# Two-layer network with RWKV-style, latent-attention and gated-recurrent mixing, and feed-forward

A Trainium2 kernel in Tile, and a series of changes to it. Each change is traced through the code, then its result is given.

Dense products run on the tensor engine as three float32r matmuls over high and low parts, which `split` makes for the weights that `wload` streams in. In the first layer `a_mats` forms the scores of each chunk in PSUM, copies them under mask `rw` into the zeroed `A_all`, and copies two unmasked 32 by 32 diagonal blocks of each into `sc5`. The vector engine transposes those to `u` and forward-substitutes inside 16 by 16 blocks of `f`; matmuls with the masked, farther entries and three correction steps extend the result to the 64 by 64 inverses in `Rm`. `chain` and `finish` then walk eight chunks with `A4`, `Rm` and `uv`. Tagged pools hand out slots at a tile's first write and take them back after its last access, and the tracked accesses order the engines.

## The inputs

The reference program's inputs, by name, type and shape:

~~~text
x: float32 [1, 512, 1024]
c: float32 [1, 1024]
positions: int32 [1, 512]
ada_w: float32 [2, 1024, 6144]
ada_b: float32 [2, 6144]
norm_mix: float32 [2, 1024]
norm_ffn: float32 [2, 1024]
w_in_even: float32 [1, 1024, 2464]
mla_q_norm: float32 [1, 384]
mla_w_uq: float32 [1, 384, 768]
mla_kv_norm: float32 [1, 256]
mla_w_ukv: float32 [1, 256, 1024]
rwkv_mu: float32 [1, 1792]
rwkv_w0: float32 [1, 512]
rwkv_w2: float32 [1, 64, 512]
rwkv_a0: float32 [1, 512]
rwkv_a2: float32 [1, 64, 512]
rwkv_g2: float32 [1, 128, 512]
rwkv_k_k: float32 [1, 512]
rwkv_k_a: float32 [1, 512]
rwkv_r_k: float32 [1, 8, 64]
rwkv_ln_w: float32 [1, 512]
rwkv_ln_b: float32 [1, 512]
w_out_even: float32 [1, 1024, 1024]
w_in_odd: float32 [1, 1024, 4096]
hg_lb_logits: float32 [2, 1024]
hg_out_norm: float32 [1, 128]
w_out_odd: float32 [1, 1024, 1024]
ffn_w_gate: float32 [2, 1024, 2816]
ffn_w_up: float32 [2, 1024, 2816]
ffn_w_down: float32 [2, 2816, 1024]
final_norm: float32 [1024]
~~~

## The kernel

This version passes the check below. Parts that the changes do not touch are left out, as marked.

~~~python
from contextlib import ExitStack
from itertools import cycle
import numpy as np
import concourse.bass as bass
import concourse.tile as tile
from concourse import mybir
F32 = mybir.dt.float32
F32R = mybir.dt.float32r
I32 = mybir.dt.int32
NX = 2
MJ, MK = 2, 1
HEAD_OUT = (1, 2, 2, 3)
ADA_A = [1, 2, 1, 0]
ADA_H = [1, 3, 2, 2, 5, 2, 1, 4]
BF16 = mybir.dt.bfloat16
U8 = mybir.dt.uint8
AF = mybir.ActivationFunctionType
ALU = mybir.AluOpType
AX = mybir.AxisListType
PSUM = bass.MemoryType.PSUM
P = 128
T = 512
D = 1024
KT = 8
NB = 4
HID = 2816
HT = 22
C_DEC = float(np.exp(-0.5))
EPS = 1e-6
SCALE = 96.0 ** -0.5
NEG = -1.0e30
TWO_PI = 6.283185307179586
PI2_A = 6.28125
MAGIC = 12582912.0
def _cut(v, bits):
    m, e = np.frexp(v)
    return float(np.ldexp(np.floor(m * 2.0 ** bits), e - bits))
PI2_B = _cut(TWO_PI - PI2_A, 11)
PI2_C = float(np.float32(TWO_PI - PI2_A - PI2_B))
INV_FREQ = np.array([
# ... lines 41 to 44 left out
class Cols:
    def __init__(self):
        self.at, self.n = {}, 0
    def add(self, name, n):
        self.at[name] = (self.n, n)
        self.n += n
PRM = Cols()
for _n, _k in (("ada_b", 96), ("norm_mix", 16), ("norm_ffn", 16), ("final_norm", 8),
               ("q_norm", 3), ("kv_norm", 2), ("mu", 14), ("w0", 4), ("a0", 4), ("k_k", 4),
               ("k_a", 4), ("r_k", 4), ("ln_b", 4), ("ln_w", 4), ("lb", 16), ("out_norm", 1)):
    PRM.add(_n, _k)
CST = Cols()
for _n, _k in (("ident", 128), ("cent", 128), ("BB", 128), ("B2", 2), ("invf", 1), ("phase", 1)):
    CST.add(_n, _k)
MSK = Cols()
for _n, _k in (("rw", 256), ("hg", 80), ("diag", 32)):
    MSK.add(_n, _k)
def _const_arrays():
    c = np.zeros((P, CST.n), np.float32)
    m = np.zeros((P, MSK.n), np.float32)
    i = np.arange(P)
    def put(a, cols, name, v):
        o, n = cols.at[name]
        a[:, o:o + n] = v
    put(c, CST, "ident", np.eye(P))
    causal = np.where(np.arange(T)[None] <= i[:, None] + 3 * P, 0.0, NEG).astype(np.float32)
    put(c, CST, "BB", i[:, None] // 64 == i[None] // 64)
    put(c, CST, "cent", np.eye(P) - (i[:, None] // 64 == i[None] // 64) / 64.0)
    e = (i[:64, None] % 32 == i[None] % 32).astype(np.float32)
    put(c, CST, "B2", np.stack([i < 64, i >= 64], 1))
    f = np.concatenate([INV_FREQ, INV_FREQ, -INV_FREQ, INV_FREQ])
    put(c, CST, "invf", np.concatenate([f, f])[:, None])
    ph = np.concatenate([np.full(32, np.pi / 2), np.zeros(32)])
    put(c, CST, "phase", np.concatenate([ph, ph])[:, None])
    s, t = i[:, None] % 64, i[None] % 64
    far = (s < t) & (s // 16 != t // 16)
    low = np.where(i[:, None] < 64, s < t, far)
    even = np.where(i[None] < 64, s <= t, low)
    low = np.where(i[:, None] < 64, far, s < t)
    odd = np.where(i[None] < 64, low, s <= t)
    put(m, MSK, "rw", np.concatenate([even, odd], 1))
    s = i[:, None]
    lv = []
    s, j = s % 32, np.arange(32)
    for b in (1, 2, 4, 8, 16):
        tr = j[(j // b) % 2 == 1][None]
        lv.append((s // b + 1 == tr // b) & ((s // b) % 2 == 0))
    put(m, MSK, "hg", np.concatenate(lv, 1))
    put(m, MSK, "diag", s == j[None])
    return c, m, e, causal
def _build(tc, I, out, dbg=None):
    nc = tc.nc
    with ExitStack() as ctx:
        _body(ctx, tc, nc, I, out, dbg or {})
def _body(ctx, tc, nc, I, out, dbg):
    V, S_, G, TE = nc.vector, nc.scalar, nc.gpsimd, nc.tensor
    cnt = [0]
    def nm(s):
        cnt[0] += 1
        return f"{s}_{cnt[0]}"
    def pools(stack, *specs, space=None):
        def make(bufs, n=T, dt=F32):
            tag = nm("p")
            kw = {"space": space} if space else {}
            pool = stack.enter_context(tc.tile_pool(name=tag, bufs=bufs, **kw))
            return lambda d=None: pool.tile([P, n], d or dt, tag=tag, name=nm("t"))
        return [make(*sp) if isinstance(sp, tuple) else make(sp) for sp in specs]
    cp = ctx.enter_context(tc.tile_pool(name="cp", bufs=1))
    WR, WH, WL = pools(ctx, (2, 1024), (2, 1024, F32R), (2, 1024, F32R))
    tp = ctx.enter_context(tc.tile_pool(name="tp", bufs=8))
    X_, = pools(ctx, 8)
    TB = {1: 4, 2: 4, 4: 8, 8: 6}
    def t_(n, dt=F32, own=""):
        return tp.tile([P, n], dt, tag=f"t{n}{own}", name=nm("t"), bufs=4 if own else TB[n])
    def dump(name, ap):
        if name in dbg:
            nc.sync.dma_start(out=dbg[name], in_=ap)
    def load(pool, name, n, dt=F32):
        t = pool.tile([P, n], dt, name="c_" + name)
        nc.sync.dma_start(out=t, in_=I[name])
        return t
    cond = cp.tile([P, D], F32, name="cond")
# ... lines 127 to 131 left out
    cst = cp.tile([P, CST.n], F32, name="cst")
    nc.sync.dma_start(out=cst[:, :P], in_=I["cst"][:, :P])
    ones, means = cp.tile([P, 1], F32, name="ones"), cp.tile([P, 2], F32, name="means")
# ... lines 135 to 137 left out
    msk = cp.tile([P, MSK.n], U8, name="msk")
    def pr(name, j=0, n=1):
        o, _ = PRM.at[name]
        return prm[:, o + j:o + j + n]
    def cs_(name):
        o, n = CST.at[name]
        return cst[:, o:o + n]
    def mk(name, j=0, n=None):
        o, w = MSK.at[name]
        return msk[:, o + j:o + j + (n or w)]
    ident = cs_("ident")
    blk = lambda b: slice(b * P, (b + 1) * P)
    c4 = lambda t: t.rearrange("p (c t) -> p c t", c=4)
    c8 = lambda t: t.rearrange("p (c t) -> p c t", c=8)
    def split(raw, hi, lo, n=T):
        S_.copy(hi[:, :n], raw[:, :n])
        V.tensor_tensor(out=lo[:, :n], in0=raw[:, :n], in1=hi[:, :n].bitcast(F32), op=ALU.subtract)
    wsets, wnext = [(WR, WH, WL)], [0]
    def wload(ap, n, keep=False):
        wnext[0] += 1
        R, H, L = wsets[wnext[0] % len(wsets)]
        raw = R()
        nc.sync.dma_start(out=raw[:, :n], in_=ap)
        hi, lo = H(), L()
        split(raw, hi, lo, n)
        return (hi, lo, raw) if keep else (hi, lo)
    def mm3(ps, w, offs, xs, first=True, last=True):
        n = len(offs)
        hi, lo = w
        for q, o in enumerate(offs):
            xh, xl = xs[q]
            a, b = hi[:, o:o + P], lo[:, o:o + P]
            TE.matmul(ps, a, xh, start=first and q == 0, stop=False)
            TE.matmul(ps, b, xh, start=False, stop=False)
            TE.matmul(ps, a, xl, start=False, stop=last and q == n - 1)
    OFF = [k * P for k in range(KT)]
    early = []
    def dense(PA, ap, xs):
        w = early.pop(0) if early else wload(ap, len(xs) * P)
        ps = PA()
        mm3(ps, w, OFF[:len(xs)], xs)
        return ps
# ... lines 180 to 199 left out
    def transpose4(ps, src):
        for b in range(NB):
            TE.transpose(ps[:, blk(b)], src[:, blk(b)], ident)
    class Stats:
        def __init__(self, n, alloc):
            self.n, self.alloc, self.acc, self.last = n, alloc, None, None
        def close(self):
            V.tensor_tensor(out=self.acc, in0=self.acc, in1=self.last, op=ALU.add)
            self.last = None
        def add(self, x):
            if self.acc is None:
                self.acc = self.last
            elif self.last is not None:
                V.tensor_tensor(out=self.acc, in0=self.acc, in1=self.last, op=ALU.add)
            self.last = self.alloc()
            S_.activation(self.last, x, AF.Square)
        def end(self, PB):
            ps = PB()
            ts = [t for t in (self.acc, self.last) if t is not None]
            for t in ts:
                for b in range(NB):
                    TE.matmul(ps[:, b:b + 1], t[:, blk(b)], ones, start=t is ts[0] and b == 0,
                              stop=t is ts[-1] and b == NB - 1)
            return rsqrt(ps[:, :NB], NB, 1.0 / self.n, EPS)
    def token_bc(y, PB):
        ps = PB()
        for b in range(NB):
            TE.matmul(ps[:, blk(b)], y[:, b:b + 1].to_broadcast([P, P]), ident, start=b == 0, stop=b == NB - 1)
        return ps
    S_.activation(cond[0:1], cond[0:1], AF.Silu)
    half_b = cp.tile([P, 96], F32, name="half_b")
    V.tensor_single_scalar(out=half_b, in_=pr("ada_b", 0, 96), scalar=0.5, op=ALU.mult)
    mods = [cp.tile([P, 48], F32, name=f"mod{l}") for l in range(2)]
    gA = [[cp.tile([P, KT], F32, name=f"gA{l}{s}") for s in range(2)] for l in range(2)]
    def ada(l, j, alloc):
# ... lines 235 to 244 left out
        if q == 1:
            S_.activation(mod, a[:, 0:1], AF.Identity, bias=pr("ada_b", i))
        else:
            S_.activation(a, a, AF.Identity, bias=half_b[:, i:i + 1], accum_out=mod)
        for s, name, o in ((0, "norm_mix", 8), (1, "norm_ffn", 32)):
            if o <= j < o + 8:
                g = pr(name, 8 * l + j - o)
                S_.activation(gA[l][s][:, j - o:j - o + 1], mod, AF.Identity, scale=g, bias=g)
    def mod_tile(l, s, k, rb, M_, H_):
        sh = 24 * s + k
        u = M_()
        V.scalar_tensor_tensor(out=u, in0=xT[k], scalar=gA[l][s][:, k:k + 1], in1=rb, op0=ALU.mult, op1=ALU.mult)
        b = mods[l][:, sh:sh + 1]
        hi, lo = H_(), H_()
        S_.activation(hi, u, AF.Identity, bias=b)
        V.scalar_tensor_tensor(out=lo, in0=u, scalar=b, in1=hi.bitcast(F32), op0=ALU.add, op1=ALU.subtract)
        return hi, lo
    def norm_h(l, s, y, M_, H_, PB):
        rb = token_bc(y, PB)
        return [mod_tile(l, s, k, rb, M_, H_) for k in range(KT)]
    def residual(ps, k, gate, stats):
        V.scalar_tensor_tensor(out=xT[k], in0=ps, scalar=gate, in1=xT[k], op0=ALU.mult, op1=ALU.add)
        if stats:
            stats.add(xT[k])
    def ahead(l, s, ap, nxt, xg, ps, bp, rb):
        hi, lo, raw = wload(ap, D, keep=True)
        for k in range(KT):
            mm3(ps, (hi, lo), [k * P], [xg[k]], first=k == 0, last=k == KT - 1)
# ... lines 273 to 275 left out
        b = t_(1, own="b")
        S_.copy(b, bp[:, 0:1])
        early.extend(wload(n, D) for n in nxt)
        def end():
            w = WR()
            t, rbs = w[:, :T], w[:, T:]
            S_.copy(rbs, rb)
            V.tensor_tensor(out=t, in0=ps, in1=rbs, op=ALU.mult)
            return t, b, rbs
        return end
    def scaled(l, s, k, alloc):
        g = gA[l][s][:, k:k + 1]
        hi, lo = alloc(), alloc()
        S_.activation(hi, xT[k], AF.Copy, scale=g)
        V.scalar_tensor_tensor(out=lo, in0=xT[k], scalar=g, in1=hi.bitcast(F32), op0=ALU.mult, op1=ALU.subtract)
        return hi, lo
    def ffn(l, rb, first, extra=(), nxt=None):
        with ExitStack() as st:
            M_, A_, AD = pools(st, 8, (22, T, F32R), (2, 1024))
            PA = lambda: next(banks)()
            todo = list(extra)
            due = [0.0]
            def more(n):
                due[0] += n
                while todo and due[0] >= 1:
                    due[0] -= 1
                    ada(*todo.pop(0), AD)
# ... lines 303 to 307 left out
            for half in range(2):
                acts = []
                for j in range(half * nh, half * nh + nh):
                    sg = M_()
                    if j == 0:
                        S_.activation(sg, first[0], AF.Silu, bias=first[1])
                    else:
                        S_.activation(sg, dense(PA, I[f"fg{l}"][j], hs), AF.Silu)
                    V.tensor_tensor(out=sg, in0=dense(PA, I[f"fu{l}"][j], hs), in1=sg, op=ALU.mult)
                    hi, lo = A_(), A_()
                    split(sg, hi, lo)
                    acts.append((hi, lo))
                    more(MJ)
                for k in range(KT):
# ... lines 322 to 326 left out
                    if half and nxt is not None:
                        xg.append(scaled(l + 1, 0, k, H_))
                    more(MK)
            rb = token_bc(stats.end(PB), PB)
            return rb, ahead(l + 1, 0, nxt[0], nxt[1:], xg, PA(), PB(), rb) if nxt is not None else None
    later = iter(range(16, 40))
    def gates(n, alloc):
        for _ in range(n):
            ada(0, next(later), alloc)
    with ExitStack() as l0:
        AB, RP, M_ = pools(l0, (1, 8 * 1024), 21, 20)
        HR = lambda: M_(F32R)
        lp = l0.enter_context(tc.tile_pool(name="lp", bufs=1))
        yh = [None] * KT
        pairs = [None] * 4
        e_all = lp.tile([P, 32], F32, name="e_all")
        bv = [lp.tile([P, T], F32, name=f"bv{p}") for p in range(4)]
        causal = lp.tile([P, T], BF16, name="causal")
        trig = lp.tile([P, T], F32, name="trig")
        onesr = trig[0:1, :P]
        V.memset(onesr, 1.0)
        with ExitStack() as st:
            PC, = pools(st, 2, space=PSUM)
            for q in range(2):
                ps, cq = PC(), cond[:, q * T:(q + 1) * T]
                TE.matmul(ps, onesr, cq[0:1], start=True, stop=True)
                (V.tensor_copy if q else S_.copy)(cq, ps)
        A_all = AB()
        A5 = A_all.rearrange("p (e g w q f) -> p e g w q f", e=2, g=4, w=2, q=4)
        A4 = [A5[:, :, c // 2, c % 2] for c in range(8)]
        chunk = lambda t, c: t[c // 4][:, (c // 2 % 2) * 256 + (c % 2) * P:(c // 2 % 2) * 256 + (c % 2) * P + P]
        SCA, = pools(l0, (1, 1024))
        with ExitStack() as ph:
            RT, = pools(ph, 9)
            pp = ph.enter_context(tc.tile_pool(name="pp", bufs=1))
            omu = pp.tile([P, 14], F32, name="omu")
            V.tensor_scalar(out=omu, in0=pr("mu", 0, 14), scalar1=-1.0, scalar2=1.0, op0=ALU.mult, op1=ALU.add)
            oka = pp.tile([P, 4], F32, name="oka")
            V.tensor_scalar(out=oka, in0=pr("k_a", 0, 4), scalar1=-1.0, scalar2=1.0, op0=ALU.mult, op1=ALU.add)
            G.memset(A_all, 0.0)
            rst = pp.tile([P, T], F32, name="rst")
            G.memset(rst, 1.0)
            G.memset(c8(rst)[:, :, 0:1], 0.0)
            def shifted(j, ps, alloc):
                o = alloc()
                S_.activation(o, ps, AF.Copy, scale=omu[:, j:j + 1])
                V.scalar_tensor_tensor(out=o[:, 1:], in0=ps[:, :T - 1], scalar=pr("mu", j), in1=o[:, 1:],
                                       op0=ALU.mult, op1=ALU.add)
                return o
            hs = []
            with ExitStack() as st:
                PA, PP = pools(st, 6, 2, space=PSUM)
# ... lines 379 to 384 left out
                for k in range(KT):
                    ada(0, 8 + k, RP)
                    ada(0, k, RP)
                    hs.append(mod_tile(0, 0, k, rb, M_, HR))
                    w = wload(I["win0a"][k], 768)
                    for j in range(6):
                        mm3(ps6[j], w, [j * P], [hs[k]], first=k == 0, last=k == KT - 1)
                pre = {j: shifted(j, ps6[j], RT if j == 0 else RP if j in (1, 4) else X_) for j in (5, 4, 0, 2, 3, 1)}
            PS, PT, PO = pools(l0, 2, 1, 1, space=PSUM)
            PP, PA1, PA2 = pools(ph, 1, 1, 2, space=PSUM)
            banks = cycle((PA2, PA2, PA1))
            PA = lambda: next(banks)()
# ... lines 397 to 407 left out
            def rw_prep(p, d, wa):
                k, r, v = d["k"], d["r"], d["v"]
                zw = PT()
                TE.matmul(zw, w2a2[0:64, blk(p)], wa[0:64], start=True, stop=True)
                sw = RT()
                S_.activation(sw, zw, AF.Sigmoid, bias=pr("w0", p))
                za = PO()
                TE.matmul(za, w2a2[64:128, blk(p)], wa[64:128], start=True, stop=True)
                a = RT()
                S_.activation(a, za, AF.Sigmoid, bias=pr("a0", p))
                cs = RT()
                S_.activation(cs, k, AF.Square, scale=pr("k_k", p))
                ss = PP()
                for b in range(NB):
# ... lines 422 to 426 left out
                transpose4(rb, cs)
                kk = RT()
                V.scalar_tensor_tensor(out=kk, in0=k, scalar=pr("k_k", p), in1=rb, op0=ALU.mult, op1=ALU.mult)
                pi = RT()
                V.tensor_tensor_scan(pi, rst, sw, 0.0, ALU.mult, ALU.add)
                mid = t_(8)
                V.tensor_copy(mid.unsqueeze(2), c8(pi)[:, :, 31:32])
                V.tensor_tensor(out=c8(pi), in0=c8(pi), in1=mid.unsqueeze(2).to_broadcast([P, 8, 64]),
                                op=ALU.subtract)
                pw = sw
                S_.activation(pw, pi, AF.Exp, scale=-C_DEC)
                S_.activation(pi, pi, AF.Exp, scale=C_DEC)
                pm, pn = t_(8), t_(8)
                S_.activation(pm, mid, AF.Exp, scale=C_DEC)
                S_.activation(pn, mid, AF.Exp, scale=-C_DEC)
                V.tensor_tensor(out=e_all[:, 8 * p:8 * p + 7].unsqueeze(2), in0=c8(pw)[:, 0:7, 63:64],
                                in1=pn[:, 1:8].unsqueeze(2), op=ALU.mult)
                k2 = cs
                V.tensor_scalar(out=k2, in0=a, scalar1=pr("k_a", p), scalar2=oka[:, p:p + 1],
                                op0=ALU.mult, op1=ALU.add)
                V.tensor_tensor(out=k2, in0=k2, in1=k, op=ALU.mult)
                rk = k
                V.scalar_tensor_tensor(out=rk, in0=r, scalar=pr("r_k", p), in1=k2, op0=ALU.mult, op1=ALU.mult)
                yield
                bp = PP()
                TE.matmul(bp, cs_("BB"), rk, start=True, stop=True)
                V.tensor_tensor(out=bv[p], in0=bp, in1=v, op=ALU.mult)
                S_.activation(bv[p], bv[p], AF.Identity, bias=pr("ln_b", p))
                ar, bk = [RP(), RP()], [RP(), RP()]
                g2v = lambda t, q: t[:, 256 * q:256 * q + 256].rearrange("p (g t) -> p g t", g=2)
                g4v = lambda t, q: t[:, 256 * q:256 * q + 256].rearrange("p (g w t) -> p g w t", g=2, w=2)
                inner = lambda t: t.rearrange("p (g x) -> p g x", g=2)[:, :, 64:192]
                inner4 = lambda t: t.rearrange("p (g w t) -> p g w t", g=2, w=4)[:, :, 1:3, :]
                outer = lambda t: t.rearrange("p (g w t) -> p g w t", g=2, w=4)[:, :, 0:4:3, :]
                for q in range(2):
                    V.tensor_tensor(out=inner(ar[q])[:, :, 1:], in0=g2v(kk, q)[:, :, 1:],
                                    in1=g2v(pw, q)[:, :, :P - 1], op=ALU.mult)
                    V.tensor_tensor(out=inner4(ar[q])[:, :, :, 0:1], in0=g4v(kk, q)[:, :, :, 0:1],
# ... lines 465 to 468 left out
                for q in range(2):
                    V.tensor_tensor(out=inner(bk[q]), in0=g2v(kk, q), in1=g2v(pi, q), op=ALU.mult)
                    V.tensor_tensor(out=outer(bk[q]), in0=g4v(k2, q), in1=g4v(pi, q), op=ALU.mult)
                pairs[p] = dict(ar=ar, bk=bk, v=v)
            sc = SCA()
            sc5 = sc.rearrange("p (j g h) -> p g h j", j=32, g=4)
            def a_mats(p):
                for hp in range(2):
                    rows = slice(64 * hp, 64 * hp + 64)
                    for w in range(2):
                        ps = (PT, PO)[w]()
                        for g in range(4):
                            c = 2 * g + w
                            TE.matmul(ps[:, blk(g)], chunk(pairs[p]["bk"], c)[rows], chunk(pairs[p]["ar"], c)[rows],
                                      start=g == 0, stop=g == 3)
                        dst = A5[:, hp, :, w, p]
                        V.copy_predicated(dst, mk("rw", P * w, P).unsqueeze(1).to_broadcast([P, 4, P]), c4(ps))
                        o = 64 - 64 * w
                        for b in range(2):
                            rr = slice(o + 32 * b, o + 32 * b + 32)
                            S_.copy(sc5[rr, :, 4 * hp + p], c4(ps)[rr, :, o + 32 * b:o + 32 * b + 32])
            proj = lambda j, alloc: pre[j] if j < 6 else shifted(j, dense(PA, I["win0"][j - 6], hs), alloc)
            wa = proj(0, RT)
            S_.activation(wa[0:64], wa[0:64], AF.Tanh)
            todo = iter(())
            for p in range(4):
                d = {}
                d["k"] = proj(2 + 3 * p, X_)
                next(todo, None)
                d["r"] = proj(3 + 3 * p, X_)
                for _ in todo:
                    pass
                if p:
                    a_mats(p - 1)
                d["v"] = proj(4 + 3 * p, RP)
                if p == 0:
                    sg = proj(1, RP)
                    S_.activation(sg, sg, AF.Sigmoid)
                todo = rw_prep(p, d, wa)
                next(todo)
                gates(ADA_A[p], RP)
            for _ in todo:
                pass
            a_mats(3)
        with ExitStack() as ph:
            RM, = pools(ph, 4)
            Rm = []
            with ExitStack() as st:
                SC, XI = pools(st, (2, 1024), 4)
                tmp_, = pools(st, (2, P))
                PG, = pools(st, 4, space=PSUM)
                u, f = SC(), SC()
                V.transpose(u, sc)
                G.memset(f, 0.0)
                G.memset(f[:, 0:1024:33], 1.0)
                def at(t, row, col, *dims):
                    return bass.AP(tensor=t.tensor, offset=t.offset + 32 * row + col,
                                   ap=[list(t.ap[0])] + [list(d) for d in dims])
                for s in range(15):
                    n, m = 15 - s, s + 1
                    d = tmp_()[:, :2 * n * m].rearrange("p (b t m) -> p b t m", b=2, t=n)
                    V.tensor_tensor(out=d, in0=at(u, s + 1, s, (528, 2), (32, n), (0, m)),
                                    in1=at(f, s, 0, (528, 2), (0, n), (1, m)), op=ALU.mult)
                    rows = at(f, s + 1, 0, (528, 2), (32, n), (1, m))
                    V.tensor_tensor(out=rows, in0=rows, in1=d, op=ALU.add)
                rc, tn = SCA(), SC()
                V.transpose(tn, f.rearrange("p (t m) -> p m t", t=32))
                V.transpose(rc, f)
                blocks = lambda t, g: t.rearrange("p (j g h) -> p g h j", j=32, g=4)[:, g]
                h64 = lambda h: slice(64 * h, 64 * h + 64)
                rs, es = [], []
                for g in range(4):
                    r = RM()
                    G.memset(r, 0.0)
                    r3 = r.rearrange("p (h t) -> p h t", h=8)
                    for o in (0, 64):
                        S_.copy(r3[o:o + 32, :, 0:32], blocks(rc, g)[o:o + 32])
                        S_.copy(r3[o + 32:o + 64, :, 32:64], blocks(rc, g)[o + 32:o + 64])
                    rs.append(r)
                    Rm.append(r3)
                    if g % 2 == 0:
                        eb = [PG(), PG()]
                    for h in range(8):
                        for b in range(2):
                            for o in (0, 64):
                                rows = slice(o + 32 * b, o + 32 * b + 32)
                                TE.matmul(eb[b][o:o + 64, 256 * (g % 2) + 32 * h:256 * (g % 2) + 32 * h + 32],
                                          A4[2 * g + 1 - o // 64][rows, h // 4, h % 4, o:o + 64],
                                          blocks(tn, g)[rows, h], start=True, stop=True,
                                          tile_position=(o + 32 * b, o))
                    if g % 2:
                        es.append(SC())
                        for b in range(2):
                            S_.copy(es[-1].rearrange("p (x b j) -> p x b j", b=2, j=32)[:, :, b],
                                    eb[b].rearrange("p (x j) -> p x j", j=32))
                for g in range(4):
                    e, x, r = es[g // 2], rs[g], rs[g]
                    for i in range(3):
                        xp = PG()
                        for h in range(8):
                            for o in (0, 64):
                                TE.matmul(xp[o:o + 64, h64(h)], e[o:o + 64, 512 * (g % 2) + 64 * h:512 * (g % 2) + 64 * h + 64],
                                          x[o:o + 64, h64(h)],
                                          start=True, stop=True, tile_position=(o, o))
                        x = XI() if i < 2 else r
                        V.tensor_tensor(out=x, in0=xp, in1=r, op=ALU.add)
            with ExitStack() as st:
                XS, YS, YN, UV, BN, SN = pools(st, 1, 2, 1, 3, 2, (2, 256))
                PX, PU, PT_ = pools(st, 2, 1, 1, space=PSUM)
                sb = SCA()
                G.memset(sb, 0.0)
                sbd = [sb[:, 512 * i:512 * i + 512] for i in range(2)]
                bd = lambda t, q: t.rearrange("p (q v) -> p q v", q=4)[64 * q:64 * q + 64, :, 64 * q:64 * q + 64]
                for p in range(4):
                    yh[4 + p] = (RP(F32R), RP(F32R))
                def natural(g):
                    ps = PT_()
                    for p in range(4):
                        TE.matmul(ps[:, blk(p)], pairs[p]["v"][:, blk(g)], cs_("cent"), start=p == 0, stop=p == 3)
                    ev, od = UV(), UV()
                    S_.copy(ev[0:64], ps[0:64])
                    S_.copy(od[64:128], ps[64:128])
                    G.memset(ev[64:128], 0.0)
                    G.memset(od[0:64], 0.0)
                    return ev, od
                h64 = lambda h: slice(64 * h, 64 * h + 64)
                e3 = e_all.rearrange("p (q c) -> p q c", q=4)
                state = [None]
                def chain(c, uv, bn):
                    w = c % 2
                    o, yo = (0, 64) if w else (64, 0)
                    orow = slice(o, o + 64)
                    ps = PX()
                    if c:
# ... lines 603 to 605 left out
                    for h in range(8):
                        TE.matmul(ps[orow, h64(h)], A4[c][:, h % 2, h // 2, orow], uv[:, h64(h)],
                                  start=c == 0 and h == 0, stop=h == 7, tile_position=(0, o))
                    xs = XS()
                    S_.copy(xs[orow], ps[orow])
                    ups = PU()
                    for h in range(8):
                        TE.matmul(ups[orow, h64(h)], Rm[c // 2][orow, (h % 2) * 4 + h // 2], xs[orow, h64(h)],
                                  start=h == 0, stop=h == 7, tile_position=(o, o))
                    V.tensor_copy(uv[orow], ups[orow])
                    if c < 7:
                        sps = PU()
                        for h in range(8):
                            TE.matmul(sps[64 * (h % 2):64 * (h % 2) + 64, h64(h // 2)], bn[:, h64(h)], uv[:, h64(h)],
                                      start=h < 2, stop=h >= 6, tile_position=(0, 64 * (h % 2)))
                        ec = e3[:, :, c:c + 1].to_broadcast([P, 4, 64])
                        q4 = lambda t: t.rearrange("p (q v) -> p q v", q=4)
                        new = sbd[(c + 1) % 2]
                        t = sps[:, :256]
# ... lines 625 to 627 left out
                        for q in range(2):
                            rows = slice(64 * q, 64 * q + 64)
                            V.tensor_tensor(out=bd(new, q), in0=q4(t)[rows], in1=ec[rows], op=ALU.mult)
                        if c < 6:
                            state[0] = SN()
                            V.tensor_tensor(out=q4(state[0]), in0=q4(t), in1=ec, op=ALU.mult)
                    return ps, yo
                def finish(c, uv, xy, yo, ys):
                    yrow = slice(yo, yo + 64)
                    for h in range(8):
                        TE.matmul(xy[yrow, h64(h)], A4[c][:, h % 2, h // 2, yrow], uv[:, h64(h)],
                                  start=c == 0 and h == 0, stop=h == 7, tile_position=(0, yo))
                    S_.copy(ys[yrow], xy[yrow])
                def group_norm(g, ys):
                    b8 = lambda t: t.unsqueeze(2).to_broadcast([P, 8, 64])
                    sq = YN()
                    S_.activation(sq, ys, AF.Square)
                    var = t_(8)
                    V.tensor_reduce(out=var, in_=c8(sq), axis=AX.X, op=ALU.add)
                    rs = rsqrt(var, 8, 1.0 / 64, 64e-5)
                    V.tensor_tensor(out=c8(ys), in0=c8(ys), in1=b8(rs), op=ALU.mult)
                    ps = PT_()
                    transpose4(ps, ys)
                    yf = YN()
                    for p in range(4):
                        V.scalar_tensor_tensor(out=yf[:, blk(p)], in0=ps[:, blk(p)], scalar=pr("ln_w", p),
                                               in1=bv[p][:, blk(g)], op0=ALU.mult, op1=ALU.add)
                    ps = PT_()
# ... lines 656 to 658 left out
                    for p in range(4):
                        hi, lo = yh[4 + p]
                        S_.copy(hi[:, blk(g)], yf[:, blk(p)])
                        V.tensor_tensor(out=lo[:, blk(g)], in0=yf[:, blk(p)], in1=hi[:, blk(g)].bitcast(F32),
                                        op=ALU.subtract)
                def keys(c):
                    ps = PT_()
                    for p in range(4):
                        TE.transpose(ps[:, blk(p)], chunk(pairs[p]["bk"], c), ident)
                    bn = BN()
                    S_.copy(bn, ps)
                    return bn
                nat = {}
                bns = {}
                done = None
                for c in range(8):
# ... lines 675 to 677 left out
                    uv = nat[c // 2][c % 2]
                    bn = keys(c) if c < 7 else None
                    xy, yo = chain(c, uv, bn)
                    if done:
# ... lines 682 to 692 left out
        def reduce(turn, consts):
            V.tensor_scalar(out=n, in0=ang, scalar1=1.0 / turn, scalar2=MAGIC, op0=ALU.mult, op1=ALU.add)
            V.tensor_scalar(out=n, in0=n, scalar1=-MAGIC, scalar2=None, op0=ALU.add)
            for c in consts:
                V.scalar_tensor_tensor(out=ang, in0=n, scalar=-c, in1=ang, op0=ALU.mult, op1=ALU.add)
# ... lines 698 to 706 left out
        for j in range(5):
            ps = dense(PS, I["winl"][j], hs)
            gain = pr("kv_norm", j) if j < 2 else pr("q_norm", j - 2)
            hi, lo = (HR(), HR()) if j < 2 else (X_(F32R), X_(F32R))
            S_.activation(hi, ps, AF.Copy, scale=gain)
            V.scalar_tensor_tensor(out=lo, in0=ps, scalar=gain, in1=hi.bitcast(F32), op0=ALU.mult, op1=ALU.subtract)
            lat.append((hi, lo))
            sq = X_()
            S_.activation(sq, ps, AF.Square)
            if j in (0, 2):
                acc = sq
            else:
                V.tensor_tensor(out=acc, in0=acc, in1=sq, op=ALU.add)
            if j in (1, 4):
# ... lines 721 to 726 left out
        kr = M_()
        S_.copy(kr[0:64], ps[0:64])
        rkq = lp.tile([P, 12], F32, name="rkq")
        rs = rsqrt(sums[:, :8], 8, 1.0, EPS, own="l")
        V.tensor_copy(rkq[:, :8], rs)
        V.tensor_single_scalar(out=rkq[:, 8:12], in_=rs[:, 4:8], scalar=-SCALE, op=ALU.mult)
        V.tensor_tensor(out=kr[0:64], in0=kr[0:64], in1=trig[0:64], op=ALU.mult)
        kr4, em = PS(), M_()
        nc.sync.dma_start(out=em[0:64, :P], in_=I["E"])
        TE.matmul(kr4, em[0:64, :P], kr[0:64], start=True, stop=True)
        kT = [M_(), M_()]
        for q in range(2):
            rope = slice(64, 128) if q == 0 else slice(0, 64)
            S_.copy(kT[q][rope], kr4[rope])
        wv = wload(I["wv"], 1024)
        vn = [M_() for _ in range(NB)]
        for b in range(NB):
            ps = PS()
            for k in range(2):
                (ch, cl), cols = ckv[k], slice(k * T, (k + 1) * T)
                TE.matmul(ps, ch[:, blk(b)], wv[0][:, cols], start=k == 0, stop=False)
                TE.matmul(ps, ch[:, blk(b)], wv[1][:, cols], start=False, stop=False)
                TE.matmul(ps, cl[:, blk(b)], wv[0][:, cols], start=False, stop=k == 1)
            S_.activation(vn[b], ps, AF.Copy, scale=rkq[:, b:b + 1])
        rbk = M_()
        V.tensor_copy(c4(rbk), rkq[:, 0:4].unsqueeze(2).to_broadcast([P, NB, P]))
# ... lines 753 to 813 left out
        PR, = pools(l0, 4, space=PSUM)
        xs = []
        def out_rwkv(n):
            for _ in range(n):
                k = len(xs)
                x = RP()
                nc.sync.dma_start(out=x, in_=I["xT"][k])
                ps = dense(PR, I["wo0"][k, :, T:], yh[4:])
                V.scalar_tensor_tensor(out=x, in0=ps, scalar=mods[0][:, 16 + k:17 + k], in1=x,
                                       op0=ALU.mult, op1=ALU.add)
                xs.append(x)
# ... lines 825 to 849 left out
    H_, = pools(ctx, (16, T, F32R))
    PA, PB, PC, PD = pools(ctx, 3, 2, 2, 1, space=PSUM)
# ... lines 852 to 854 left out
    with ExitStack() as l1:
        M_, R_, C_, Z_, N_, D_, O_ = pools(l1, 8, 10, 8, (4, 256), (2, P), (2, P), (16, T, F32R))
        lp = l1.enter_context(tc.tile_pool(name="lp1", bufs=1))
        lb, olb = lp.tile([P, 8], F32, name="lb"), lp.tile([P, 8], F32, name="olb")
# ... lines 859 to 893 left out
        def hg_mix(h, f, kk, q, vt, gt):
# ... lines 895 to 948 left out
            S = None
            for c in range(NB):
# ... lines 951 to 954 left out
                if c < NB - 1:
# ... lines 956 to 963 left out
                    S = n
# ... lines 965 to 988 left out
    with ExitStack() as st:
        M_, = pools(st, 12)
# ... lines 991 to 994 left out
def _tiles(w, cols=None):
    k, n = w.shape
    return w.reshape(k // P, P, n // P, P).transpose(2, 1, 0, 3).reshape(n // P, P, k)
# ... lines 998 to 1047 left out
def kernel(**inputs):
# ... lines 1049 to 1052 left out
    I = {k: nc.dram_tensor(f"in_{k}", v.shape, mybir.dt.from_np(v.dtype), kind="ExternalInput").ap()
         for k, v in arrays.items()}
    out = nc.dram_tensor("out_0", (KT, P, T), F32, kind="ExternalOutput").ap()
# ... lines 1056 to 1061 left out
~~~

## The check

Each version is built for the chip and then run in the instruction-level simulator with its race detector on. The run must end, and the outputs must be finite and agree with the reference within bounds. A version can fail by a data race (a PSUM bank conflict among them), a semaphore race, a deadlock, NaN or inf, wrong values, a read of memory that it has not written, or a refusal by the build. The simulator fills memory that was never written with NaN and refuses most reads of bytes that still belong to an earlier tile. Tile gives a tile its slot at its first write; tiles of one tag take their slots in the order in which the code first writes them, while other ready work may be reordered; a deadlock over slots is found when the kernel is built.

## Change 1, to the kernel above

~~~diff
--- before.py
+++ after.py
@@ -442,8 +442,7 @@
                 V.tensor_tensor(out=e_all[:, 8 * p:8 * p + 7].unsqueeze(2), in0=c8(pw)[:, 0:7, 63:64],
                                 in1=pn[:, 1:8].unsqueeze(2), op=ALU.mult)
                 k2 = cs
-                V.tensor_scalar(out=k2, in0=a, scalar1=pr("k_a", p), scalar2=oka[:, p:p + 1],
-                                op0=ALU.mult, op1=ALU.add)
+                S_.activation(k2, a, AF.Identity, scale=pr("k_a", p), bias=oka[:, p:p + 1])
                 V.tensor_tensor(out=k2, in0=k2, in1=k, op=ALU.mult)
                 rk = k
                 V.scalar_tensor_tensor(out=rk, in0=r, scalar=pr("r_k", p), in1=k2, op0=ALU.mult, op1=ALU.mult)
@@ -486,7 +485,7 @@
                         o = 64 - 64 * w
                         for b in range(2):
                             rr = slice(o + 32 * b, o + 32 * b + 32)
-                            S_.copy(sc5[rr, :, 4 * hp + p], c4(ps)[rr, :, o + 32 * b:o + 32 * b + 32])
+                            S_.copy(sc5[rr, :, 4 * hp + p], dst[rr, :, o + 32 * b:o + 32 * b + 32])
             proj = lambda j, alloc: pre[j] if j < 6 else shifted(j, dense(PA, I["win0"][j - 6], hs), alloc)
             wa = proj(0, RT)
             S_.activation(wa[0:64], wa[0:64], AF.Tanh)
~~~

The first `k2` product moves from a vector `tensor_scalar` to a scalar-engine `activation`, and the copies into `sc5` in `a_mats` read `dst` instead of `c4(ps)`. Two things are to be checked: whether `activation` with `scale=pr("k_a", p)` and `bias=oka[:, p:p + 1]` yields the same `k2`, and whether `dst` holds, under mask `rw`, every score that the `f` recurrence reads through `u`.

`activation` computes `func(scale * in + bias)`, and the Trainium skill's page "ScalarE: Activation LUTs" lets scale and bias be `[128,1]` pointers, applied as one fused multiply-add. `pr("k_a", p)` and `oka[:, p:p + 1]` are such columns, and `AF.Identity` adds nothing further. `k2` is the same up to rounding, and the multiply by `k` reads it after the write.

`dst` receives a score only where `rw` is set and otherwise keeps the 0.0 of `G.memset(A_all, 0.0)`. The copies take the two 32 by 32 diagonal blocks of rows and columns `o` to `o + 64`, with `o` 64 for w = 0 and 0 for w = 1. In both places the mask is `far`, which is false wherever `s // 16 == t // 16`.

The recurrence reads `at(u, s + 1, s, (528, 2), (32, n), (0, m))`. Since 528 is 16 * 32 + 16, it reads only the 120 pairs s < t inside each of the two 16 by 16 diagonal blocks, and all are now 0.0. `f` therefore stays the identity. `es` carries only `far` entries, so `Rm` lacks every coupling inside a block, and `chain` computes `ups` from a wrong inverse.

Verdict: it gives wrong values.

Result: the version gave wrong values.

~~~text
output 0 (1, 512, 1024): relative error 8.143e-02 (under 2e-2 is asked for); farthest at (0, 191, 504): 19.375375747680664 for -7.418464183807373
~~~

## Change 2, to the kernel above

~~~diff
--- before.py
+++ after.py
@@ -77,11 +77,8 @@
     ph = np.concatenate([np.full(32, np.pi / 2), np.zeros(32)])
     put(c, CST, "phase", np.concatenate([ph, ph])[:, None])
     s, t = i[:, None] % 64, i[None] % 64
-    far = (s < t) & (s // 16 != t // 16)
-    low = np.where(i[:, None] < 64, s < t, far)
-    even = np.where(i[None] < 64, s <= t, low)
-    low = np.where(i[:, None] < 64, far, s < t)
-    odd = np.where(i[None] < 64, low, s <= t)
+    even = np.where(i[None] < 64, s <= t, s < t)
+    odd = np.where(i[None] < 64, s < t, s <= t)
     put(m, MSK, "rw", np.concatenate([even, odd], 1))
     s = i[:, None]
     lv = []
@@ -486,7 +483,7 @@
                         o = 64 - 64 * w
                         for b in range(2):
                             rr = slice(o + 32 * b, o + 32 * b + 32)
-                            S_.copy(sc5[rr, :, 4 * hp + p], c4(ps)[rr, :, o + 32 * b:o + 32 * b + 32])
+                            S_.copy(sc5[rr, :, 4 * hp + p], dst[rr, :, o + 32 * b:o + 32 * b + 32])
             proj = lambda j, alloc: pre[j] if j < 6 else shifted(j, dense(PA, I["win0"][j - 6], hs), alloc)
             wa = proj(0, RT)
             S_.activation(wa[0:64], wa[0:64], AF.Tanh)
@@ -514,9 +511,9 @@
             RM, = pools(ph, 4)
             Rm = []
             with ExitStack() as st:
-                SC, XI = pools(st, (2, 1024), 4)
-                tmp_, = pools(st, (2, P))
-                PG, = pools(st, 4, space=PSUM)
+                SC, GS = pools(st, (2, 1024), (2, 256))
+                tmp_, = pools(st, (2, 1024))
+                PG, = pools(st, 2, space=PSUM)
                 u, f = SC(), SC()
                 V.transpose(u, sc)
                 G.memset(f, 0.0)
@@ -531,47 +528,51 @@
                                     in1=at(f, s, 0, (528, 2), (0, n), (1, m)), op=ALU.mult)
                     rows = at(f, s + 1, 0, (528, 2), (32, n), (1, m))
                     V.tensor_tensor(out=rows, in0=rows, in1=d, op=ALU.add)
+                y = tmp_()[:, :256].rearrange("p (t m) -> p t m", t=16)
+                for m in range(0, 16, 4):
+                    n = 16 - m
+                    d = tmp_()[:, :64 * n].rearrange("p (t m s) -> p t m s", t=16, m=4)
+                    V.tensor_tensor(out=d, in0=at(u, 16, m, (32, 16), (0, 4), (1, n)),
+                                    in1=at(f, m, m, (0, 16), (1, 4), (32, n)), op=ALU.mult)
+                    V.tensor_reduce(out=y[:, :, m:m + 4], in_=d, axis=AX.X, op=ALU.add)
+                ya = y[:, 0:1, 0:1]
+                for t in range(0, 16, 4):
+                    n = t + 4
+                    d = tmp_()[:, :64 * n].rearrange("p (t m s) -> p t m s", t=4, m=16)
+                    V.tensor_tensor(out=d, in0=at(f, 16 + t, 16, (32, 4), (0, 16), (1, n)),
+                                    in1=at(ya, 0, 0, (0, 4), (1, 16), (16, n)), op=ALU.mult)
+                    V.tensor_reduce(out=at(f, 16 + t, 0, (32, 4), (1, 16)), in_=d, axis=AX.X, op=ALU.add)
                 rc, tn = SCA(), SC()
                 V.transpose(tn, f.rearrange("p (t m) -> p m t", t=32))
                 V.transpose(rc, f)
                 blocks = lambda t, g: t.rearrange("p (j g h) -> p g h j", j=32, g=4)[:, g]
-                h64 = lambda h: slice(64 * h, 64 * h + 64)
-                rs, es = [], []
                 for g in range(4):
+                    gp = PG()
+                    for w in range(2):
+                        o = 64 - 64 * w
+                        for h in range(8):
+                            TE.matmul(gp[o + 32:o + 64, h * 32:h * 32 + 32],
+                                      A4[2 * g + w][o:o + 32, h // 4, h % 4, o + 32:o + 64],
+                                      blocks(tn, g)[o:o + 32, h], start=True, stop=True,
+                                      tile_position=(o, o + 32))
+                    gs = GS()
+                    for o in (0, 64):
+                        S_.copy(gs[o + 32:o + 64], gp[o + 32:o + 64, :256])
+                    wp_ = PG()
+                    for o in (0, 64):
+                        for h in range(8):
+                            TE.matmul(wp_[o:o + 32, h * 32:h * 32 + 32], gs[o + 32:o + 64, h * 32:h * 32 + 32],
+                                      blocks(rc, g)[o + 32:o + 64, h], start=True, stop=True,
+                                      tile_position=(o + 32, o))
                     r = RM()
                     G.memset(r, 0.0)
                     r3 = r.rearrange("p (h t) -> p h t", h=8)
                     for o in (0, 64):
                         S_.copy(r3[o:o + 32, :, 0:32], blocks(rc, g)[o:o + 32])
                         S_.copy(r3[o + 32:o + 64, :, 32:64], blocks(rc, g)[o + 32:o + 64])
-                    rs.append(r)
+                        V.tensor_copy(r3[o:o + 32, :, 32:64],
+                                      wp_[o:o + 32, :256].rearrange("p (h t) -> p h t", h=8))
                     Rm.append(r3)
-                    if g % 2 == 0:
-                        eb = [PG(), PG()]
-                    for h in range(8):
-                        for b in range(2):
-                            for o in (0, 64):
-                                rows = slice(o + 32 * b, o + 32 * b + 32)
-                                TE.matmul(eb[b][o:o + 64, 256 * (g % 2) + 32 * h:256 * (g % 2) + 32 * h + 32],
-                                          A4[2 * g + 1 - o // 64][rows, h // 4, h % 4, o:o + 64],
-                                          blocks(tn, g)[rows, h], start=True, stop=True,
-                                          tile_position=(o + 32 * b, o))
-                    if g % 2:
-                        es.append(SC())
-                        for b in range(2):
-                            S_.copy(es[-1].rearrange("p (x b j) -> p x b j", b=2, j=32)[:, :, b],
-                                    eb[b].rearrange("p (x j) -> p x j", j=32))
-                for g in range(4):
-                    e, x, r = es[g // 2], rs[g], rs[g]
-                    for i in range(3):
-                        xp = PG()
-                        for h in range(8):
-                            for o in (0, 64):
-                                TE.matmul(xp[o:o + 64, h64(h)], e[o:o + 64, 512 * (g % 2) + 64 * h:512 * (g % 2) + 64 * h + 64],
-                                          x[o:o + 64, h64(h)],
-                                          start=True, stop=True, tile_position=(o, o))
-                        x = XI() if i < 2 else r
-                        V.tensor_tensor(out=x, in0=xp, in1=r, op=ALU.add)
             with ExitStack() as st:
                 XS, YS, YN, UV, BN, SN = pools(st, 1, 2, 1, 3, 2, (2, 256))
                 PX, PU, PT_ = pools(st, 2, 1, 1, space=PSUM)
~~~

The change simplifies mask `rw`, fills `sc5` from `dst`, and replaces the iterated correction of `Rm` with a blockwise inverse using `y`, `gp` and `wp_`. Two things are to be checked: whether `y` and the successive `d` tiles can share the two slots of `tmp_`, and whether the entries that `rw` newly admits into `A_all` leave the products in `chain` and `finish` correct.

`tmp_` has two slots of 1024 columns. `y` is named first, but its first write is the `tensor_reduce` at m = 0, after that pass has written its `d`. From then on `y` holds one slot, and the other serves the remaining `d` tiles in turn, each released by the `tensor_reduce` that reads it. The widest `d`, 64 * 16 columns, just fits. The reads of `u` all have s < t, which the new mask keeps in `dst`.

The newly admitted entries lie in rows and columns `o` to `o + 64`, with `o` 64 for even chunks and 0 for odd ones. In `chain` those rows meet `uv[orow]`, where `natural` wrote zeros with `G.memset(ev[64:128], 0.0)` or `G.memset(od[0:64], 0.0)`. `V.tensor_copy(uv[orow], ups[orow])` replaces them only after the product has passed through `xs` into `ups`, so the entries contribute zero. `finish` reads columns `yrow`, the other half, whose mask is still `s <= t`. The two new loops multiply `u` and `f` into `y`, then `f` and `y` into rows 16 to 31, columns 0 to 15 of `f`, which completes the 32 by 32 inverses. `gp` and `wp_` form the off-diagonal block of the 64 by 64 inverse from s < t scores, so `Rm` is complete.

Verdict: it passes the check.

Result: the version passed the check.

## Change 3, to the kernel above

~~~diff
--- before.py
+++ after.py
@@ -514,9 +514,9 @@
             RM, = pools(ph, 4)
             Rm = []
             with ExitStack() as st:
-                SC, XI = pools(st, (2, 1024), 4)
+                SC, ES, XI = pools(st, (2, 1024), 2, 2)
                 tmp_, = pools(st, (2, P))
-                PG, = pools(st, 4, space=PSUM)
+                PG, = pools(st, 2, space=PSUM)
                 u, f = SC(), SC()
                 V.transpose(u, sc)
                 G.memset(f, 0.0)
~~~

The change cuts the `XI` and `PG` pools from four buffers to two each and declares a two-buffer pool `ES`, leaving the code that allocates tiles as printed. Two things are to be checked: whether the `eb` pairs and the `xp` tiles can all obtain slots from two `PG` buffers, and whether each `x` from `XI` keeps its slot until its last matmul has read it.

The first loop writes an `eb` pair at g = 0 and uses it again at g = 1; the next pair is first written at g = 2. Each pair is read last by the two `S_.copy` calls into `es[-1]` at odd g. Two slots hold one pair, and the g = 2 matmuls wait for those copies, which need only matmuls already issued and an `SC` slot. The first `es` takes the slot of `f` after both transposes; the second takes that of `tn` after the g = 3 matmuls. Each of the twelve `xp` tiles is read by one `V.tensor_tensor` and then released, so no wait closes a circle.

Per g, `x = XI() if i < 2 else r` takes two `XI` tiles. The one from i = 0 is read by the matmuls of i = 1, the one from i = 1 by those of i = 2. A slot returns only after all accesses of its tile, so the next group's first two adds wait for those matmuls. `ES` is never written and takes no slot.

Verdict: it passes the check.

Result: the version passed the check.

## Change 4, on top of change 2

~~~diff
--- before.py
+++ after.py
@@ -483,7 +483,7 @@
                         o = 64 - 64 * w
                         for b in range(2):
                             rr = slice(o + 32 * b, o + 32 * b + 32)
-                            S_.copy(sc5[rr, :, 4 * hp + p], dst[rr, :, o + 32 * b:o + 32 * b + 32])
+                            S_.copy(sc5[rr, :, 4 * hp + p], c4(ps)[rr, :, o + 32 * b:o + 32 * b + 32])
             proj = lambda j, alloc: pre[j] if j < 6 else shifted(j, dense(PA, I["win0"][j - 6], hs), alloc)
             wa = proj(0, RT)
             S_.activation(wa[0:64], wa[0:64], AF.Tanh)
~~~

The copies into `sc5` in `a_mats` go back to reading the unmasked scores in `c4(ps)` instead of the masked `dst`. Two things are to be checked: whether every element of `u` that the recurrence and the `y` product read is one that mask `rw` would have kept, and whether `ps` keeps its PSUM slot until both copies have read it.

After `V.transpose(u, sc)`, `u` holds the score (s, t) at row t, column s of each 32 by 32 block. The recurrence reads rows 16b + s + 1 onward at column 16b + s, inside one 16-row block. The `y` product reads rows 16 to 31 at columns 0 to 15. Every such column is below its row, so s < t, and the mask of the version it starts from is true there; `c4(ps)` and `dst` agree on all of them. The other entries, now unmasked, are all written because the four matmuls fill all 512 columns of `ps`, and neither product reads them.

`ps` comes from `(PT, PO)[w]()`, and each of these pools has one slot. Its readers are `V.copy_predicated` and the two `S_.copy` calls. The next tile of the tag, for instance from the other `hp` or from `zw` and `za` in `rw_prep`, gets the slot at its first write, after all three reads. Vector and scalar accesses to this one bank are serialized by the dependency tracking, so the collision described on the Trainium skill's page "PSUM — Partial Sum Buffer" does not arise.

Verdict: it passes the check.

Result: the version passed the check.
